# Hybrid block: conformer, short convolution, cross-attention branches, gated merge, squared-ReLU MLP

A Trainium2 kernel in Tile, and a series of changes to it. Each change is traced through the code, then its result is given.

The kernel streams weight rows through `raw` buffers. ScalarE and VectorE split them into a rounded high part `wh` and a remainder `wl`, and TensorE forms three products per term into eight `bank` slots of PSUM. `fetch` runs `LOOK = 4` units ahead of the matmuls, and `between()` pops deferred work from `steps` and `taps` at fixed points of a matmul loop. `block` computes a two-by-two grid of output quarters in `C11` to `C22`; rows named in a pair list go through a scheme with four extra accumulators `P1`, `P6`, `Q5` and `P7`, which `gather` or `gather_add` combines. Large activations share thirteen `t8` slots and small ones the tags of `sm`. Data dependencies between tiles order the engines, and within a tag slots are handed out in the order of first writes.

## The inputs

The reference program's inputs, by name, type and shape:

~~~text
x: float32 [1, 256, 2048]
mem: float32 [1, 256, 2048]
g_mix_pre: float32 [1, 2048]
w_in: float32 [1, 2048, 12288]
conv_a_w: float32 [1, 31, 1024]
conv_a_b: float32 [1, 1024]
ln_a_g: float32 [1, 1024]
ln_a_b: float32 [1, 1024]
w_a_out: float32 [1, 1024, 2048]
conv_b_w: float32 [1, 3, 1024]
w_b_out: float32 [1, 1024, 2048]
g_mem: float32 [1, 2048]
w_kv: float32 [1, 2048, 2048]
w_x_out: float32 [1, 1024, 2048]
w_o: float32 [1, 2048, 2048]
g_mix_post: float32 [1, 2048]
g_mlp_pre: float32 [1, 2048]
w_up: float32 [1, 2048, 8192]
w_down: float32 [1, 8192, 2048]
g_mlp_post: float32 [1, 2048]
~~~

## The kernel

This version passes the check below.

~~~python
from contextlib import ExitStack
import concourse.bass as bass
import concourse.tile as tile
from concourse import mybir
from concourse.masks import make_identity
from concourse._compat import with_exitstack
F32 = mybir.dt.float32
F32R = mybir.dt.float32r
BF16 = mybir.dt.bfloat16
AF = mybir.ActivationFunctionType
ALU = mybir.AluOpType
AX = mybir.AxisListType
P = 128
D = 2048
T = 256
KD = D // P
CH = 1024
NH = 4
HD = 256
FF = 8192
EPS = 1e-6
KA = 31
KB = 3
NC5 = 512
QS = HD ** -0.5
C_AV, C_AG, C_SB, C_SC, C_SX, C_Q, C_G = 0, 1024, 2048, 3072, 4096, 5120, 6144
V_MIX, V_MEM, V_MLP = 0, 16, 32
V_CAB, V_LNG, V_LNB = 48, 56, 64
V_CBW = 72
V_CAW = 96
V_N = 96 + KA * 8
TAPS = 3
X_PAIRS = ((0, 8), (1, 9), (2, 10))
GATES = ((0, 3), (2, 3), (0, 3))
O_PAIRS = ((0, 4), (1, 5), (2, 6))
D_PAIRS = ((0, 4), (1, 5))
TQ = ((0, 0), (1, 0), (0, 1), (1, 1))
LOOK = 4
PRIO = 400
RAW = 6
@with_exitstack
def tile_hybrid_block(ctx, tc, x, head, xT, mem, memT, vecs, w_in, w_a_out, w_b_out, w_kv, w_x_out, w_o,
                      g_mix_post, w_up, w_down, g_mlp_post, out):
    nc = tc.nc
    const = ctx.enter_context(tc.tile_pool(name="const", bufs=1))
    wp = ctx.enter_context(tc.tile_pool(name="wp", bufs=2))
    big = ctx.enter_context(tc.tile_pool(name="big", bufs=13))
    sm = ctx.enter_context(tc.tile_pool(name="sm", bufs=2))
    dram = ctx.enter_context(tc.tile_pool(name="dram", bufs=1, space=bass.MemoryType.DRAM))
    ps = ctx.enter_context(tc.tile_pool(name="ps", bufs=8, space=bass.MemoryType.PSUM))
    uid = [0]
    def name(p):
        uid[0] += 1
        return f"{p}_{uid[0]}"
    def bank():
        return ps.tile([P, 512], F32, tag="bank", name=name("bank"))
    def t8(shape, dt=F32):
        return big.tile(shape, dt, tag="t8", name=name("t8"))
    def t1k(cols=T, bufs=6):
        return sm.tile([P, cols], F32, tag=f"t{cols}", name=name("s"), bufs=bufs)
    def tiny(cols, bufs=12):
        return sm.tile([P, cols], F32, tag=f"tiny{cols}", name=name("y"), bufs=bufs)
    def mm(o, a, b, start, stop):
        nc.tensor.matmul(o, a, b, start=start, stop=stop)
    units = []
    ready = []
    pace = [None]
    def plan(w, row0, col0, nk=KD, sizes=None, gain=None):
        k = 0
        got = []
        for s in sizes or [2] * (nk // 2):
            units.append((w, row0 + k * P, col0, s, None if gain is None else gain + k))
            got.append((len(units) - 1, k, s))
            k += s
        return got
    def plan_rows(w, row0, col0, nk, pairs=(), lead=2, hold=0):
        taken = [k for p in pairs for k in p]
        rows = [("row", k, None) for k in range(nk) if k not in taken]
        parts = [(4 * j + at, what, k, j) for j, (k0, k1) in enumerate(pairs)
                 for what, k, at in (("first", k0, 0), ("second", k1, 1), ("outer", k0, 4.5), ("inner", k0, 6.5))]
        parts = [p[1:] for p in sorted(parts)]
        order, among = rows[:lead], rows[lead:-1]
        for n, p in enumerate(parts):
            while n >= hold and among and (len(among) - 0.5) * (len(parts) - hold) >= (len(rows) - 1 - lead) * (len(parts) - n):
                order.append(among.pop(0))
            order.append(p)
        got = []
        for what, k, j in order + among + rows[-1:]:
            units.append((w, row0 + k * P, col0, (what, j), None))
            got.append((what, k, j, len(units) - 1))
        return got, pairs
    held = {}
    def row_tiles():
        return (wp.tile([P, 2, NC5], F32R, tag="wh", name=name("wh"), bufs=5),
                wp.tile([P, 2, NC5], F32R, tag="wl", name=name("wl"), bufs=5))
    def fetch_row(w, r0, c0, what, j):
        part = slice(0, 2)
        if what == "inner":
            raw = held.pop(("first", j))
            del held["second", j]
        else:
            raw = wp.tile([P, 2, NC5], F32, tag="raw", name=name("raw"), bufs=RAW)
        if what == "outer":
            a, b = held["first", j], held["second", j]
            nc.vector.tensor_tensor(raw[:, 0], a[:, 1], b[:, 0], ALU.add)
            nc.vector.tensor_tensor(raw[:, 1], raw[:, 0], b[:, 1], ALU.add)
        elif what != "inner":
            nc.sync.dma_start(raw, w[r0:r0 + P, c0:c0 + 2 * NC5].rearrange("p (c n) -> p c n", c=2))
            held[what, j] = raw
            if what == "first":
                part = slice(1, 2)
        h, l = row_tiles()
        nc.scalar.copy(h[:, part], raw[:, part])
        pace[0] = nc.vector.tensor_tensor(l[:, part], raw[:, part], h[:, part].bitcast(F32), ALU.subtract).ins
        if what == "first":
            nc.gpsimd.dma_start(raw[:, 1], raw[:, 0], accum_op=ALU.add)
        elif what == "second":
            nc.gpsimd.dma_start(held["first", j][:, 0], raw[:, 0], accum_op=ALU.add)
        ready.append([(h[:, q], l[:, q]) for q in range(2)])
    def fetch_next():
        w, r0, c0, s, gain = units[len(ready)]
        if isinstance(s, tuple):
            return fetch_row(w, r0, c0, *s)
        raw = wp.tile([P, s, NC5], F32, tag="raw", name=name("raw"), bufs=RAW)
        nc.sync.dma_start(raw, w[r0:r0 + s * P, c0:c0 + NC5].rearrange("(k p) n -> p k n", p=P))
        h = wp.tile([P, s, NC5], F32R, tag="wh", name=name("wh"), bufs=5)
        l = wp.tile([P, s, NC5], F32R, tag="wl", name=name("wl"), bufs=5)
        if gain is None:
            nc.scalar.copy(h, raw)
            pace[0] = nc.vector.tensor_tensor(l, raw, h.bitcast(F32), ALU.subtract).ins
        else:
            for j in range(s):
                g = vec[:, gain + j:gain + j + 1]
                nc.scalar.mul(h[:, j, :], raw[:, j, :], g)
                pace[0] = nc.vector.scalar_tensor_tensor(l[:, j, :], raw[:, j, :], g, h[:, j, :].bitcast(F32),
                                                         ALU.mult, ALU.subtract).ins
        parts = [(h[:, j, :], l[:, j, :]) for j in range(s)]
        ready.append(parts)
    def fetch(upto):
        with tc.high_priority(offset=PRIO):
            while len(ready) <= min(upto, len(units) - 1):
                fetch_next()
    taps = []
    steps = []
    def between(ntaps=TAPS):
        if steps:
            steps.pop(0)()
        with tc.issue_after(pace[0]):
            for _ in range(min(ntaps, len(taps))):
                taps.pop(0)()
    def soon():
        return tc.high_priority(offset=2 * PRIO)
    def drain():
        while steps:
            steps.pop(0)()
    def in_unit(u):
        fetch(u + LOOK)
        return ready[u]
    def mm_channels(acc, k0, nk, parts, act, low_first, ts=None):
        lo = 0 if ts is None else ts.start
        both = [b.rearrange("p (h t) -> p h t", h=2) for b in acc]
        both = both if ts is None else [b[:, :, ts] for b in both]
        acts = [act(k0 + j) if ts is None else act(k0 + j)[:, :, ts] for j in range(len(parts))]
        def high():
            for j, (wh, wl) in enumerate(parts):
                for c in range(4):
                    mm(both[c], wh[:, c * P:(c + 1) * P], acts[j], k0 + j == 0 and lo == 0, k0 + j == nk - 1)
        def low():
            for j, (wh, wl) in enumerate(parts):
                for c in range(4):
                    mm(both[c][:, 0], wl[:, c * P:(c + 1) * P], acts[j][:, 0], False, False)
        for part in (low, high) if low_first else (high, low):
            part()
    def channels_first(group, act, nk=KD, late=None):
        acc = [bank() for _ in range(4)]
        turn = {u: (len(group) - n) % 2 == 1 for n, (u, k0, s) in enumerate(group)}
        turn[group[0][0]] = False
        lists = [group]
        if late is not None:
            lag = len(late) // 2
            lists = [group[lag:]]
            for t in range(2):
                for u, k0, s in group[:lag]:
                    w = in_unit(u)
                    mm_channels(acc, k0, nk, w, act, turn[u], slice(t * P, (t + 1) * P))
                    late.pop(0)()
        for u, k0, s in lists[0]:
            w = in_unit(u)
            mm_channels(acc, k0, nk, w, act, turn[u])
            if (k0 + s) % 4 == 0:
                between()
        return acc
    def mm_tokens(b, t, k, nk, wh, wl, a, cs=slice(0, NC5)):
        ts = slice(t * P, (t + 1) * P)
        b = b[:, :cs.stop - cs.start]
        mm(b, a[:, 0, ts], wh[:, cs], k == 0, False)
        mm(b, a[:, 0, ts], wl[:, cs], False, False)
        mm(b, a[:, 1, ts], wh[:, cs], False, k == nk - 1)
    def tokens_first(group, act, nk=KD, late=None, fine=False):
        acc = [bank() for _ in range(3 if fine else 2)]
        parts = [[(acc[0], slice(0, NC5))], [(acc[1], slice(0, NC5))]]
        if fine:
            parts[1] = [(acc[1], slice(0, T)), (acc[2], slice(T, NC5))]
        def do(group, t, parts):
            for u, k0, s in group:
                w = in_unit(u)
                for j in range(s):
                    for b, cs in parts:
                        mm_tokens(b, t, k0 + j, nk, *w[j], act(k0 + j), cs)
        for unit in group if late is None else group[:-4]:
            u, k0, s = unit
            w = in_unit(u)
            for j in range(s):
                for t in range(2):
                    for b, cs in parts[t]:
                        mm_tokens(b, t, k0 + j, nk, *w[j], act(k0 + j), cs)
            if (k0 + s) % 4 == 0:
                between()
        if late is not None:
            for t in range(2):
                do(group[-4:-2], t, parts[t])
                late.pop(0)(acc)
                for part in parts[t]:
                    do(group[-2:], t, [part])
                    late.pop(0)(acc)
        return acc
    def block(rows, act, forms=None, gathered=None):
        todo = []
        rows, pairs = rows
        def tile_of(k, t):
            return lambda: [act(k)[:, i, t * P:(t + 1) * P] for i in range(2)]
        def form(j, i):
            return lambda: [f[:, j, i, :] for f in forms]
        for what, k, j, u in rows:
            if what == "row":
                todo += [(u, f"C{t + 1}{2 - q}", tile_of(k, t), q) for t, q in TQ]
            elif what == "first":
                todo.append((u, "P1", tile_of(k, 0), 1))
            elif what == "second":
                todo += [(u, "C11", tile_of(k, 0), 1), (u, "C12", form(j, 3), 0)]
            elif what == "outer":
                todo += [(u, "P6", form(j, 1), 0), (u, "C21", tile_of(pairs[j][1], 1), 1)]
            else:
                todo += [(u, "Q5", form(j, 0), 1), (u, "P7", form(j, 2), 0)]
        todo[:8] = sorted(todo[:8], key=lambda x: x[1])
        last = {x[1]: i for i, x in enumerate(todo)}
        end = max((i for c, i in last.items() if c[0] != "C"), default=None)
        acc = {}
        for i, (u, c, a, q) in enumerate(todo):
            wh, wl = in_unit(u)[q]
            ah, al = a()
            first = c not in acc
            if first:
                acc[c] = bank()
            mm(acc[c], ah, wh, first, False)
            mm(acc[c], ah, wl, False, False)
            mm(acc[c], al, wh, False, i == last[c])
            if i == end:
                with soon():
                    gathered(acc)
            if i % 8 == 7:
                between()
        return acc
    def t512():
        return sm.tile([P, NC5], F32, tag="u512", name=name("u"), bufs=3)
    def gather(acc, sums):
        p1, u2 = sums(0, 1), t512()
        nc.scalar.copy(p1, acc["P1"])
        nc.vector.tensor_tensor(u2, acc["P6"], p1, ALU.add)
        nc.vector.tensor_tensor(sums(1, 1), acc["P7"], u2, ALU.add)
        nc.vector.tensor_tensor(sums(0, 0), acc["Q5"], u2, ALU.subtract)
        nc.vector.tensor_tensor(sums(1, 0), acc["Q5"], sums(1, 1), ALU.subtract)
    def gather_add(acc, sums):
        p1, u3 = t512(), t512()
        nc.scalar.copy(p1, acc["P1"])
        nc.vector.tensor_tensor(sums(0, 1), acc["P1"], sums(0, 1), ALU.add)
        nc.vector.tensor_tensor(p1, acc["P6"], p1, ALU.add)
        nc.vector.tensor_tensor(u3, acc["P7"], p1, ALU.add)
        nc.vector.tensor_tensor(p1, acc["Q5"], p1, ALU.subtract)
        nc.vector.tensor_tensor(sums(1, 1), sums(1, 1), u3, ALU.add)
        nc.vector.tensor_tensor(u3, acc["Q5"], u3, ALU.subtract)
        nc.vector.tensor_tensor(sums(0, 0), sums(0, 0), p1, ALU.add)
        nc.vector.tensor_tensor(sums(1, 0), sums(1, 0), u3, ALU.add)
    def halves(b, dst):
        t = t1k()
        nc.scalar.copy(t, b[:, T:])
        nc.vector.tensor_tensor(dst, b[:, :T], t, ALU.add)
    def split(src, dst_h, dst_l):
        nc.scalar.copy(dst_h, src)
        nc.vector.tensor_tensor(dst_l, src, dst_h.bitcast(F32), ALU.subtract)
    def pair(tiles):
        return lambda k: tiles[k // 4][:, k % 4]
    g_gate, g_y, g_up, g_dn = {}, {}, {}, {}
    g_q = [plan(w_in, 0, C_Q + i * NC5, sizes=[1, 1] + [2] * 7 if i == 0 else None) for i in range(2)]
    g_k, g_v, g_ag, g_av = [None] * 2, [None] * 2, [None] * 2, [None] * 2
    def plan_conformer(i):
        g_ag[i] = plan(w_in, 0, C_AG + i * NC5)
        g_av[i] = plan(w_in, 0, C_AV + i * NC5)
    plan_conformer(0)
    plan_conformer(1)
    for i in range(2):
        g_k[i] = plan(w_kv, 0, i * NC5)
        g_v[i] = plan(w_kv, 0, CH + i * NC5)
    def lagged(b, w):
        for n in range(2):
            g_gate[b, n] = plan_rows(w_in, 0, C_G + b * D + n * 2 * NC5, KD, X_PAIRS[:GATES[b][n]])
            g_y[b, n] = plan_rows(w, 0, n * 2 * NC5, 8)
    g_sc, g_sx, g_sb = [], [], []
    lagged(2, w_x_out)
    for i in range(2):
        g_sc.append(plan(w_in, 0, C_SC + i * NC5))
        g_sx.append(plan(w_in, 0, C_SX + i * NC5))
        g_sb.append(plan(w_in, 0, C_SB + i * NC5))
    lagged(1, w_b_out)
    lagged(0, w_a_out)
    g_o = [plan_rows(w_o, 0, 0, KD, O_PAIRS, hold=5), None] + [plan(w_o, 0, n * NC5) for n in (2, 3)]
    for blk in range(4):
        for g in range(4):
            g_up[blk, g] = plan(w_up, 0, blk * D + g * NC5, gain=V_MLP)
        for n in range(2):
            if blk < 3 or n == 0:
                g_dn[blk, n] = plan_rows(w_down, blk * D, n * 2 * NC5, KD, D_PAIRS, lead=4)
    for n in (2, 3):
        g_dn[3, n] = plan(w_down, 3 * D, n * NC5)
    vec = const.tile([P, V_N], F32, name="vec")
    ones = const.tile([P, P], F32, name="ones")
    nc.vector.memset(ones, 1.0)
    warm = const.tile([P, 1], F32, name="warm")
    nc.scalar.activation(warm, ones[:, 0:1], AF.Square)
    raws = {}
    def load_T(src, goff, tiles, k0, n):
        if src is head:
            both = t8([P, 1 + T])
            nc.sync.dma_start(both, head)
            raw = both[:, 1:].rearrange("p (k t) -> p k t", k=1)
        else:
            raw = t8([P, n, T])
            nc.sync.dma_start(raw, src[k0 * P:(k0 + n) * P, :].rearrange("(k p) t -> p k t", p=P))
        raws.setdefault(goff, []).append(raw)
        if k0 % 4 == 0:
            tiles.append(t8([P, 4, 2, T], F32R))
        for j in range(n):
            k = k0 + j
            g = both[:, 0:1] if src is head else vec[:, goff + k:goff + k + 1]
            hl = tiles[k // 4][:, k % 4]
            nc.scalar.mul(hl[:, 0, :], raw[:, j, :], g)
            nc.vector.scalar_tensor_tensor(hl[:, 1, :], raw[:, j, :], g, hl[:, 0, :].bitcast(F32),
                                           ALU.mult, ALU.subtract)
    xt, mt = [], []
    load_T(head, V_MIX, xt, 0, 1)
    fetch_next()
    nc.sync.dma_start(vec[:, :V_CAB], vecs[:, :V_CAB])
    fetch_next()
    for k0, n, nf in ((1, 3, 1), (4, 4, 2), (8, 4, 2), (12, 4, 2)):
        load_T(xT, V_MIX, xt, k0, n)
        for _ in range(nf):
            fetch_next()
    xg, mg = pair(xt), pair(mt)
    nc.sync.dma_start(vec[:, V_CAB:], vecs[:, V_CAB:])
    ident = const.tile([P, P], F32, name="ident")
    make_identity(nc, ident)
    mhalf = const.tile([P, 2], F32, name="mhalf")
    nc.gpsimd.memset(mhalf, -0.5)
    mean = [None]
    def rsqrt_mean(ssq, n, cols=2):
        v = tiny(cols)
        mean[0] = nc.vector.tensor_scalar(v, ssq, 1.0 / n, EPS, ALU.mult, ALU.add).ins
        r = tiny(cols)
        nc.gpsimd.tensor_tensor(r, v, mhalf[:, :cols], ALU.pow)
        return r
    def over_partitions(r, dst):
        b = bank()
        for t in range(2):
            dg = t1k(P, bufs=2)
            nc.vector.tensor_scalar(dg, ident, r[:, t:t + 1], None, ALU.mult)
            mm(b[:, t * P:(t + 1) * P], ones, dg, t == 0, t == 1)
        nc.vector.tensor_copy(dst, b[:, :T])
    def square_sum(goff, j, acc):
        raw = raws[goff][j]
        nc.scalar.activation(raw, raw, AF.Square)
        d = t1k() if j else acc
        nc.vector.tensor_reduce(d, raw.rearrange("p k t -> p t k"), AX.X, ALU.add)
        if j:
            nc.vector.tensor_tensor(acc, acc, d, ALU.add)
    def token_rsqrt(acc, n):
        b = bank()
        for t in range(2):
            mm(b[:, t:t + 1], acc[:, t * P:(t + 1) * P], ones[:, 0:1], t == 0, t == 1)
        return rsqrt_mean(b[:, 0:2], n)
    qt, kt, vt, oT, r_of = [None] * 2, [None] * 2, [None] * 2, [None] * 2, {}
    rx_bc = const.tile([P, T], F32, name="rx_bc")
    rm_bc = const.tile([P, T], F32, name="rm_bc")
    qsc = const.tile([P, 2], F32, name="qsc")
    nqsc = const.tile([P, 2], F32, name="nqsc")
    def queries(i, banks):
        qt[i] = t8([P, 4, 2, T], F32R)
        for c, b in enumerate(banks):
            s = t1k()
            halves(b, s)
            split(s, qt[i][:, c, 0, :], qt[i][:, c, 1, :])
    def keys(i, banks):
        kt[i] = t8([P, 4, 2, T], F32R)
        for c, b in enumerate(banks):
            s = t1k()
            halves(b, s)
            s2 = t1k()
            nc.vector.tensor_tensor(s2, s, rm_bc, ALU.mult)
            split(s2, kt[i][:, c, 0, :], kt[i][:, c, 1, :])
    def values(i, banks):
        vt[i] = v = t8([P, 2, 2, NC5], F32R)
        rm = r_of["m"]
        for m_, b in enumerate(banks):
            nc.scalar.mul(v[:, m_, 0, :], b, rm[:, m_:m_ + 1])
            nc.vector.scalar_tensor_tensor(v[:, m_, 1, :], b, rm[:, m_:m_ + 1], v[:, m_, 0, :].bitcast(F32),
                                           ALU.mult, ALU.subtract)
    def stats_x():
        r_of["x"] = rx = token_rsqrt(rx_bc, D)
        nc.vector.tensor_scalar(qsc, rx, QS, None, ALU.mult)
        nc.vector.tensor_scalar(nqsc, rx, -QS, None, ALU.mult)
    def stats_m():
        r_of["m"] = token_rsqrt(rm_bc, D)
    def attention(i, hd):
        st = {}
        def scores():
            sc = bank()
            for t in range(2):
                ts = slice(t * P, (t + 1) * P)
                o = sc[:, t * T:(t + 1) * T]
                for c in range(2):
                    q, kk = qt[i][:, 2 * hd + c], kt[i][:, 2 * hd + c]
                    mm(o, q[:, 0, ts], kk[:, 0], t == 0 and c == 0, False)
                    mm(o, q[:, 0, ts], kk[:, 1], False, False)
                    mm(o, q[:, 1, ts], kk[:, 0], False, t == 1 and c == 1)
            mx = tiny(2)
            nc.vector.tensor_reduce(mx, sc.rearrange("p (t m) -> p t m", t=2), AX.X, ALU.max)
            nb = tiny(2)
            nc.vector.tensor_tensor(nb, mx, nqsc, ALU.mult)
            st["pr"] = pr = t1k(2 * T, bufs=2)
            z = tiny(2)
            for t in range(2):
                nc.scalar.activation(pr[:, t * T:(t + 1) * T], sc[:, t * T:(t + 1) * T], AF.Exp,
                                     bias=nb[:, t:t + 1], scale=qsc[:, t:t + 1], accum_out=z[:, t:t + 1])
            rz = tiny(2)
            nc.vector.reciprocal(rz, z)
            for t in range(2):
                nc.vector.tensor_scalar(pr[:, t * T:(t + 1) * T], pr[:, t * T:(t + 1) * T], rz[:, t:t + 1], None,
                                        ALU.mult)
        def turn():
            pT = bank()
            for t in range(2):
                for m_ in range(2):
                    nc.tensor.transpose(pT[:, m_ * T + t * P:m_ * T + (t + 1) * P],
                                        st["pr"][:, t * T + m_ * P:t * T + (m_ + 1) * P], ident)
            st["pt"] = pt = sm.tile([P, 2, 2, T], F32R, tag="pt", name=name("pt"), bufs=1)
            split(pT.rearrange("p (m t) -> p m t", m=2), pt[:, :, 0, :], pt[:, :, 1, :])
        def mix():
            pt, v = st["pt"], vt[i]
            if hd == 0:
                oT[i] = t8([P, 4, 2, T], F32R)
            banks = []
            for c in range(2):
                b = bank()
                cs = slice((2 * hd + c) * P, (2 * hd + c + 1) * P)
                mm(b, v[:, 0, 0, cs], pt[:, 0], True, False)
                mm(b[:, :T], v[:, 0, 1, cs], pt[:, 0, 0], False, False)
                mm(b[:, :T], v[:, 1, 1, cs], pt[:, 1, 0], False, False)
                mm(b, v[:, 1, 0, cs], pt[:, 1], False, True)
                banks.append(b)
            for c, b in enumerate(banks):
                s = t1k()
                halves(b, s)
                split(s, oT[i][:, 2 * hd + c, 0, :], oT[i][:, 2 * hd + c, 1, :])
        return scores, turn, mix
    a_pad = big.tile([P, 8, KA - 1 + T], F32, tag="apad", name="a_pad", bufs=1)
    nc.gpsimd.memset(a_pad[:, :, 0:KA - 1], 0.0)
    conv = t8([P, 8, T])
    def tap(c, k):
        w = vec[:, V_CAW + k * 8 + c:V_CAW + k * 8 + c + 1]
        src = a_pad[:, c, k:k + T]
        if k == 0:
            nc.vector.tensor_scalar(conv[:, c, :], src, w, vec[:, V_CAB + c:V_CAB + c + 1], ALU.mult, ALU.add)
        else:
            nc.vector.scalar_tensor_tensor(conv[:, c, :], src, w, conv[:, c, :], ALU.mult, ALU.add)
    def conformer_in(i):
        sg = t8([P, 4, T])
        for c, b in enumerate(channels_first(g_ag[i], xg)):
            s = t1k()
            halves(b, s)
            nc.vector.tensor_tensor(s, s, rx_bc, ALU.mult)
            nc.scalar.activation(s, s, AF.Sigmoid)
            nc.vector.tensor_tensor(sg[:, c, :], s, rx_bc, ALU.mult)
        for c, b in enumerate(channels_first(g_av[i], xg)):
            s = t1k()
            halves(b, s)
            nc.vector.tensor_tensor(a_pad[:, i * 4 + c, KA - 1:], s, sg[:, c, :], ALU.mult)
        taps.extend(lambda c=c, k=k: tap(c, k) for k in range(KA) for c in range(4 * i, 4 * i + 4))
    def mem_part(k):
        load_T(memT, V_MEM, mt, 4 * k, 4)
    def sq_x(*parts):
        for j in parts:
            square_sum(V_MIX, j, rx_bc)
    def sq_m(j):
        square_sum(V_MEM, j, rm_bc)
    queries(0, channels_first(g_q[0], xg))
    steps += [lambda: sq_x(0, 1), lambda: sq_x(2, 3), lambda: sq_x(4), stats_x, lambda: over_partitions(r_of["x"], rx_bc),
              lambda: mem_part(0), lambda: mem_part(1), lambda: mem_part(2), lambda: mem_part(3),
              lambda: sq_m(0), lambda: sq_m(1), lambda: sq_m(2), lambda: sq_m(3), stats_m,
              lambda: over_partitions(r_of["m"], rm_bc)]
    queries(1, channels_first(g_q[1], xg))
    conformer_in(0)
    conformer_in(1)
    drain()
    keys(0, channels_first(g_k[0], mg))
    values(0, tokens_first(g_v[0], mg))
    a0, a1 = attention(0, 0), attention(0, 1)
    steps += [lambda: None, a0[0], a1[0], a0[1], a0[2], a1[1], a1[2]]
    keys(1, channels_first(g_k[1], mg))
    values(1, tokens_first(g_v[1], mg))
    drain()
    a0, a1 = attention(1, 0), attention(1, 1)
    steps += [lambda: None, a0[0], a1[0], a0[1], a0[2], a1[1], a1[2]]
    m = [None, None]
    def quarter_sums(tiles, pairs, into):
        n = len(pairs)
        f = t8([P, n, 4, P])
        both = t8([P, 2, n, T])
        for i in range(2):
            k = pairs[0][i]
            hl = tiles[k // 4][:, k % 4:k % 4 + n]
            nc.vector.tensor_tensor(both[:, i], hl[:, :, 0, :].bitcast(F32), hl[:, :, 1, :].bitcast(F32), ALU.add)
        a11, a21, a12, a22 = (both[:, i, :, t * P:(t + 1) * P] for i in range(2) for t in range(2))
        nc.vector.tensor_tensor(f[:, :, 0, :], a21, a22, ALU.subtract)
        nc.vector.tensor_tensor(f[:, :, 1, :], f[:, :, 0, :], a11, ALU.subtract)
        nc.vector.tensor_tensor(f[:, :, 2, :], a11, a21, ALU.subtract)
        nc.vector.tensor_tensor(f[:, :, 3, :], a12, f[:, :, 1, :], ALU.add)
        fh, fl = t8([P, n, 4, P], F32R), t8([P, n, 4, P], F32R)
        split(f, fh, fl)
        into.extend([fh, fl])
    xf, of = [], []
    def gates(b, n):
        s = t8([P, 2, 2, NC5])
        acc = block(g_gate[b, n], xg, xf, lambda acc: gather(acc, lambda t, q: s[:, t, q, :]))
        with soon():
            for t, q in TQ:
                src = acc[f"C{t + 1}{2 - q}"]
                if GATES[b][n]:
                    nc.vector.tensor_tensor(s[:, t, q, :], src, s[:, t, q, :], ALU.add)
                    src = s[:, t, q, :]
                nc.scalar.activation(s[:, t, q, :], src, AF.Sigmoid, scale=r_of["x"][:, t:t + 1])
        return s
    def out_of(b, n, act, s):
        acc = block(g_y[b, n], act)
        if b == 2:
            m[n] = t8([P, 2, 2, NC5])
        for t, q in TQ:
            y, mn, sn = acc[f"C{t + 1}{2 - q}"], m[n][:, q, t, :], s[:, t, q, :]
            if b == 2:
                nc.vector.tensor_tensor(mn, y, sn, ALU.mult)
            else:
                nc.vector.tensor_tensor(sn, y, sn, ALU.mult)
                nc.vector.tensor_tensor(mn, mn, sn, ALU.add)
    def branch(b, act, behind=lambda n: None, amid=lambda n: None):
        for n in range(2):
            s = gates(b, n)
            if n == 0:
                drain()
            amid(n)
            out_of(b, n, act, s)
            behind(2 * n)
            behind(2 * n + 1)
    steps.append(lambda: quarter_sums(xt, X_PAIRS, xf))
    branch(2, pair(oT))
    uT = [None, None]
    for i in range(2):
        cx = t8([P, 4, KB - 1 + T])
        nc.gpsimd.memset(cx[:, :, 0:KB - 1], 0.0)
        for c, b in enumerate(channels_first(g_sc[i], xg)):
            s = t1k()
            halves(b, s)
            nc.vector.tensor_tensor(cx[:, c, KB - 1:], s, rx_bc, ALU.mult)
        for c, b in enumerate(channels_first(g_sx[i], xg)):
            s = t1k()
            halves(b, s)
            nc.vector.tensor_tensor(s, s, rx_bc, ALU.mult)
            nc.vector.tensor_tensor(cx[:, c, KB - 1:], cx[:, c, KB - 1:], s, ALU.mult)
        u = t8([P, 4, T])
        for c in range(4):
            for k in range(KB):
                w = vec[:, V_CBW + k * 8 + i * 4 + c:V_CBW + k * 8 + i * 4 + c + 1]
                if k == 0:
                    nc.vector.tensor_scalar(u[:, c, :], cx[:, c, 0:T], w, None, ALU.mult)
                else:
                    nc.vector.scalar_tensor_tensor(u[:, c, :], cx[:, c, k:k + T], w, u[:, c, :], ALU.mult, ALU.add)
            nc.vector.tensor_tensor(u[:, c, :], u[:, c, :], rx_bc, ALU.mult)
        banks = channels_first(g_sb[i], xg)
        uT[i] = t8([P, 4, 2, T], F32R)
        for c, b in enumerate(banks):
            s = t1k()
            halves(b, s)
            nc.vector.tensor_tensor(s, s, u[:, c, :], ALU.mult)
            split(s, uT[i][:, c, 0, :], uT[i][:, c, 1, :])
    aT = [None, None]
    ln = {}
    def every_channel(v):
        return v.rearrange("p (o t) -> p o t", o=1).broadcast_to([P, 8, T])
    def channel_sum(src):
        ln["s"] = s = t1k()
        nc.vector.tensor_reduce(s, src.rearrange("p c t -> p t c"), AX.X, ALU.add)
    def ln_mean():
        b = bank()
        mm(b[:, :T], ones, ln["s"], True, True)
        mu = t1k()
        nc.vector.tensor_scalar(mu, b[:, :T], 1.0 / CH, None, ALU.mult)
        nc.vector.tensor_tensor(conv, conv, every_channel(mu), ALU.subtract)
    def ln_square():
        sq = t8([P, 8, T])
        nc.scalar.activation(sq, conv, AF.Square)
        channel_sum(sq)
    def ln_var():
        ln["r"] = token_rsqrt(ln["s"], CH)
    def ln_scale():
        bc = t1k()
        over_partitions(ln["r"], bc)
        nc.vector.tensor_tensor(conv, conv, every_channel(bc), ALU.mult)
    def swish():
        sg = t8([P, 8, T])
        for c in range(8):
            g, bb = vec[:, V_LNG + c:V_LNG + c + 1], vec[:, V_LNB + c:V_LNB + c + 1]
            nc.scalar.activation(sg[:, c, :], conv[:, c, :], AF.Sigmoid, bias=bb, scale=g)
            nc.vector.tensor_scalar(conv[:, c, :], conv[:, c, :], g, bb, ALU.mult, ALU.add)
        nc.vector.tensor_tensor(conv, conv, sg, ALU.mult)
    def ln_out(i):
        aT[i] = t8([P, 4, 2, T], F32R)
        split(conv[:, i * 4:(i + 1) * 4, :], aT[i][:, :, 0, :], aT[i][:, :, 1, :])
    branch(1, pair(uT))
    while taps:
        taps.pop(0)()
    steps += [lambda: channel_sum(conv), ln_mean, ln_square, ln_var, ln_scale, swish, lambda: ln_out(0),
              lambda: ln_out(1)]
    merged = [None] * 4
    def turn_merged(n):
        mtile = t8([P, 4, 2, T], F32R)
        for j in range(2):
            b = bank()
            bv = b.rearrange("p (k t) -> p k t", k=2)
            for k in range(2):
                for t in range(2):
                    nc.tensor.transpose(bv[:, k, t * P:(t + 1) * P],
                                        m[n // 2][:, n % 2, t, (2 * j + k) * P:(2 * j + k + 1) * P], ident)
            split(bv, mtile[:, 2 * j:2 * j + 2, 0, :], mtile[:, 2 * j:2 * j + 2, 1, :])
        merged[n] = mtile
    def sums_for_o(n):
        if n == 1:
            steps.append(lambda: quarter_sums(merged, O_PAIRS, of))
    branch(0, lambda k: pair(aT)(k), behind=lambda n: steps.append(lambda: turn_merged(n)), amid=sums_for_o)
    xr, x2 = [], []
    gp = a_pad.rearrange("p c t -> p (c t)")[:, :D]
    nc.sync.dma_start(gp, g_mix_post.partition_broadcast(P))
    for t in range(2):
        xr.append(t8([P, D]))
        nc.sync.dma_start(xr[t], x[t * P:(t + 1) * P, :])
        x2.append(t8([P, D]))
    sso = [const.tile([P, 4], F32, name=f"sso{t}") for t in range(2)]
    ss2 = [const.tile([P, 4], F32, name=f"ss2{t}") for t in range(2)]
    ssf = [const.tile([P, 4 + t], F32, name=f"ssf{t}") for t in range(2)]
    def junk():
        return sm.tile([P, NC5], BF16, tag="junk", name=name("junk"), bufs=2)
    def after_o(n, t, b):
        ns = slice(n * NC5, (n + 1) * NC5)
        nc.scalar.activation(junk(), b, AF.Square, accum_out=sso[t][:, n:n + 1])
        nc.vector.tensor_tensor(x2[t][:, ns], b, gp[:, ns], ALU.mult)
    def row_rsqrt(ss):
        q = tiny(1)
        nc.vector.tensor_reduce(q, ss, AX.X, ALU.add)
        return rsqrt_mean(q, D, cols=1)
    h2 = [t8([P, 4, 2, T], F32R) for _ in range(4)]
    def residual(t):
        ro = row_rsqrt(sso[t])
        for n in range(4):
            ns = slice(n * NC5, (n + 1) * NC5)
            nc.vector.scalar_tensor_tensor(x2[t][:, ns], x2[t][:, ns], ro, xr[t][:, ns], ALU.mult, ALU.add)
    def turn_x2(t, n):
        b = bank()
        bv = b.rearrange("p (k t) -> p k t", k=4)
        ts = slice(t * P, (t + 1) * P)
        for k in range(4):
            kk = n * 4 + k
            nc.tensor.transpose(bv[:, k, :], x2[t][:, kk * P:(kk + 1) * P], ident)
        with soon():
            split(bv, h2[n][:, :, 0, ts], h2[n][:, :, 1, ts])
    def o_part(t, q):
        return x2[t][:, q * NC5:(q + 1) * NC5]
    acc = block(g_o[0], pair(merged), of, lambda acc: gather(acc, o_part))
    for t, q in TQ:
        nc.vector.tensor_tensor(o_part(t, q), acc[f"C{t + 1}{2 - q}"], o_part(t, q), ALU.add)
        after_o(q, t, o_part(t, q))
    for t, b in enumerate(tokens_first(g_o[2], pair(merged))):
        after_o(2, t, b)
    drain()
    def o_0a(acc):
        pass
    def o_0b(acc):
        with soon():
            after_o(3, 0, acc[0])
            residual(0)
    def o_1a(acc):
        turn_x2(0, 0)
        turn_x2(0, 1)
    def o_1b(acc):
        with soon():
            after_o(3, 1, acc[1])
            residual(1)
        turn_x2(0, 2)
        turn_x2(0, 3)
    tokens_first(g_o[3], pair(merged), late=[o_0a, o_0b, o_1a, o_1b])
    turns = [lambda n=n: turn_x2(1, n) for n in range(4)]
    r2 = tiny(2)
    r2_bc = rm_bc
    def stats_2():
        for t in range(2):
            for n in range(4):
                ns = slice(n * NC5, (n + 1) * NC5)
                nc.scalar.activation(junk(), x2[t][:, ns], AF.Square, accum_out=ss2[t][:, n:n + 1])
            q = tiny(1)
            nc.vector.tensor_reduce(q, ss2[t], AX.X, ALU.add)
            v = tiny(1)
            nc.vector.tensor_scalar(v, q, 1.0 / D, EPS, ALU.mult, ALU.add)
            nc.gpsimd.tensor_tensor(r2[:, t:t + 1], v, mhalf[:, :1], ALU.pow)
    gq = a_pad.rearrange("p c t -> p (c t)")[:, :D]
    def load_gq():
        nc.sync.dma_start(gq, g_mlp_post.partition_broadcast(P))
    x2_kept = [dram.tile([P, D], F32, tag=f"x2{t}", name=f"x2_kept{t}") for t in range(2)]
    def keep_x2():
        for t in range(2):
            nc.sync.dma_start(x2_kept[t], x2[t])
    late_rf = []
    acc2 = [t8([P, D]) for _ in range(2)]
    def after_down(blk, n, t, b, c0=0, c1=NC5):
        b = b[:, :c1 - c0]
        ns = slice(n * NC5 + c0, n * NC5 + c1)
        nc.vector.tensor_tensor(acc2[t][:, ns], b, acc2[t][:, ns], ALU.add)
        if blk == 3:
            j = n + (c0 > 0)
            nc.scalar.activation(junk()[:, c0:c1], acc2[t][:, ns], AF.Square, accum_out=ssf[t][:, j:j + 1])
            nc.vector.tensor_tensor(res[t][:, ns], acc2[t][:, ns], gq[:, ns], ALU.mult)
    def finish(t, rf, c0, c1):
        ns = slice(c0, c1)
        nc.vector.scalar_tensor_tensor(res[t][:, ns], res[t][:, ns], rf, x2[t][:, ns], ALU.mult, ALU.add)
        nc.sync.dma_start(out[t * P:(t + 1) * P, ns], res[t][:, ns])
    def down_sums(fd, j, qa, qb):
        s = t512().rearrange("p (i t) -> p i t", i=4)
        nc.vector.tensor_tensor(s[:, 0, :], qa[:, P:], qb[:, P:], ALU.subtract)
        nc.vector.tensor_tensor(s[:, 1, :], s[:, 0, :], qa[:, :P], ALU.subtract)
        nc.vector.tensor_tensor(s[:, 2, :], qa[:, :P], qa[:, P:], ALU.subtract)
        nc.vector.tensor_tensor(s[:, 3, :], qb[:, :P], s[:, 1, :], ALU.add)
        split(s, fd[:, 0, j], fd[:, 1, j])
    for blk in range(4):
        f, kept = [], []
        fd = t8([P, 2, len(D_PAIRS), 4, P], F32R)
        for g in range(4):
            first = blk == 0 and g == 0
            if first:
                steps += [stats_2, lambda: over_partitions(r2, r2_bc), keep_x2, load_gq]
            banks = channels_first(g_up[blk, g], pair(h2),
                                   late=turns if first else None)
            ft = t8([P, 4, 2, T], F32R)
            for c, b in enumerate(banks):
                s = t1k()
                halves(b, s)
                nc.vector.scalar_tensor_tensor(s, s, 0.0, r2_bc, ALU.max, ALU.mult)
                paired = c < len(D_PAIRS)
                q = (sm.tile([P, T], F32, tag="kept", name=name("q"), bufs=len(D_PAIRS)) if g == 0 and paired else t1k())
                nc.vector.tensor_tensor(q, s, s, ALU.mult)
                split(q, ft[:, c, 0, :], ft[:, c, 1, :])
                if g == 0 and paired:
                    kept.append(q)
                elif g == 1 and paired:
                    down_sums(fd, c, kept[c], q)
            f.append(ft)
        if blk == 3:
            res = [t8([P, D]) for _ in range(2)]
            for t in range(2):
                x2[t] = t8([P, D])
                nc.sync.dma_start(x2[t], x2_kept[t])
        forms = [fd[:, i] for i in range(2)]
        for n in range(2 if blk < 3 else 1):
            def part(t, q):
                return acc2[t][:, (2 * n + q) * NC5:(2 * n + q + 1) * NC5]
            acc = block(g_dn[blk, n], pair(f), forms,
                        lambda acc: gather(acc, part) if blk == 0 else gather_add(acc, part))
            for t, q in TQ:
                after_down(blk, 2 * n + q, t, acc[f"C{t + 1}{2 - q}"])
        for n in (2, 3) if blk == 3 else ():
            if n == 3:
                def none(acc):
                    pass
                def d_0(acc):
                    after_down(3, 3, 0, acc[0])
                    rf = row_rsqrt(ssf[0])
                    for n in range(3):
                        finish(0, rf, n * NC5, (n + 1) * NC5)
                    late_rf.append(rf)
                def d_1a(acc):
                    after_down(3, 3, 1, acc[1], 0, T)
                def d_1(acc):
                    after_down(3, 3, 1, acc[2], T, NC5)
                    rf = row_rsqrt(ssf[1])
                    with tc.issue_after(mean[0]):
                        finish(0, late_rf[0], 3 * NC5, D)
                    for c0, c1 in ((0, 256), (256, 768), (768, 1408), (1408, D)):
                        finish(1, rf, c0, c1)
                tokens_first(g_dn[blk, n], pair(f), late=[none, d_0, none, d_1a, d_1], fine=True)
            else:
                for t, b in enumerate(tokens_first(g_dn[blk, n], pair(f))):
                    after_down(blk, n, t, b)
def _layout(inputs):
    import numpy as np
    def arr(n):
        return np.asarray(inputs[n])
    def cols(v):
        return v.reshape(-1, P).T
    x, mem = arr("x")[0], arr("mem")[0]
    caw, cbw = arr("conv_a_w")[0], arr("conv_b_w")[0]
    vecs = np.concatenate(
        [cols(arr("g_mix_pre")[0]), cols(arr("g_mem")[0]), cols(arr("g_mlp_pre")[0]), cols(arr("conv_a_b")[0]),
         cols(arr("ln_a_g")[0]), cols(arr("ln_a_b")[0]), cols(cbw), cols(caw)], axis=1)
    head = np.concatenate([arr("g_mix_pre")[0][:P, None], x.T[:P]], axis=1)
    arrays = {"x": x, "head": head, "xT": x.T, "mem": mem, "memT": mem.T, "vecs": vecs}
    for n in ("w_in", "w_a_out", "w_b_out", "w_kv", "w_x_out", "w_o", "g_mix_post", "w_up", "w_down", "g_mlp_post"):
        arrays[n] = arr(n)[0]
    return {f"in_{n}": np.ascontiguousarray(a) for n, a in arrays.items()}
def kernel(**inputs):
    import concourse.bacc as bacc
    from concourse.bass_utils import run_bass_kernel_spmd
    arrays = _layout(inputs)
    nc = bacc.Bacc("TRN2", target_bir_lowering=False, num_devices=1)
    args = [nc.dram_tensor(n, a.shape, mybir.dt.from_np(a.dtype), kind="ExternalInput").ap()
            for n, a in arrays.items()]
    args.append(nc.dram_tensor("out_0", (T, D), F32, kind="ExternalOutput").ap())
    with tile.TileContext(nc) as tc:
        tile_hybrid_block(tc, *args)
    r = run_bass_kernel_spmd(nc, [arrays], core_ids=[0])
    return r.results[0]["out_0"].reshape(1, T, D)
~~~

## The check

Each version is built for the chip and then run in the instruction-level simulator with its race detector on. The run must end, and the outputs must be finite and agree with the reference within bounds. A version can fail by a data race (a PSUM bank conflict among them), a semaphore race, a deadlock, NaN or inf, wrong values, a read of memory that it has not written, or a refusal by the build. The simulator fills memory that was never written with NaN and refuses most reads of bytes that still belong to an earlier tile. Tile gives a tile its slot at its first write; tiles of one tag take their slots in the order in which the code first writes them, while other ready work may be reordered; a deadlock over slots is found when the kernel is built.

## Change 1, to the kernel above

~~~diff
--- before.py
+++ after.py
@@ -262,7 +262,7 @@
                 between()
         return acc
     def t512():
-        return sm.tile([P, NC5], F32, tag="u512", name=name("u"), bufs=3)
+        return sm.tile([P, NC5], F32, tag="u512", name=name("u"), bufs=2)
     def gather(acc, sums):
         p1, u2 = sums(0, 1), t512()
         nc.scalar.copy(p1, acc["P1"])
@@ -552,13 +552,14 @@
         acc = block(g_y[b, n], act)
         if b == 2:
             m[n] = t8([P, 2, 2, NC5])
-        for t, q in TQ:
-            y, mn, sn = acc[f"C{t + 1}{2 - q}"], m[n][:, q, t, :], s[:, t, q, :]
-            if b == 2:
-                nc.vector.tensor_tensor(mn, y, sn, ALU.mult)
-            else:
-                nc.vector.tensor_tensor(sn, y, sn, ALU.mult)
-                nc.vector.tensor_tensor(mn, mn, sn, ALU.add)
+        with soon():
+            for t, q in TQ:
+                y, mn, sn = acc[f"C{t + 1}{2 - q}"], m[n][:, q, t, :], s[:, t, q, :]
+                if b == 2:
+                    nc.vector.tensor_tensor(mn, y, sn, ALU.mult)
+                else:
+                    nc.vector.tensor_tensor(sn, y, sn, ALU.mult)
+                    nc.vector.tensor_tensor(mn, mn, sn, ALU.add)
     def branch(b, act, behind=lambda n: None, amid=lambda n: None):
         for n in range(2):
             s = gates(b, n)
@@ -753,10 +754,10 @@
         nc.vector.tensor_tensor(s[:, 1, :], s[:, 0, :], qa[:, :P], ALU.subtract)
         nc.vector.tensor_tensor(s[:, 2, :], qa[:, :P], qa[:, P:], ALU.subtract)
         nc.vector.tensor_tensor(s[:, 3, :], qb[:, :P], s[:, 1, :], ALU.add)
-        split(s, fd[:, 0, j], fd[:, 1, j])
+        split(s, fd[0][:, j], fd[1][:, j])
     for blk in range(4):
         f, kept = [], []
-        fd = t8([P, 2, len(D_PAIRS), 4, P], F32R)
+        fd = [t8([P, len(D_PAIRS), 4, P], F32R) for _ in range(2)]
         for g in range(4):
             first = blk == 0 and g == 0
             if first:
@@ -782,11 +783,10 @@
             for t in range(2):
                 x2[t] = t8([P, D])
                 nc.sync.dma_start(x2[t], x2_kept[t])
-        forms = [fd[:, i] for i in range(2)]
         for n in range(2 if blk < 3 else 1):
             def part(t, q):
                 return acc2[t][:, (2 * n + q) * NC5:(2 * n + q + 1) * NC5]
-            acc = block(g_dn[blk, n], pair(f), forms,
+            acc = block(g_dn[blk, n], pair(f), fd,
                         lambda acc: gather(acc, part) if blk == 0 else gather_add(acc, part))
             for t, q in TQ:
                 after_down(blk, 2 * n + q, t, acc[f"C{t + 1}{2 - q}"])
~~~

The change cuts `u512` from three buffers to two, wraps the loop of `out_of` in `soon()`, and makes `fd` two `t8` tiles in place of one. Two things are to be checked: whether the thirteen `t8` slots serve both `fd` tiles beside `h2`, `acc2`, `f`, `x2` and `res`, and whether two `u512` slots suffice for `gather_add` and `down_sums`.

In block 0 the `t8` tiles are first written in the order `f[0]`, `f[1]`, `fd[0]`, `fd[1]`, `f[2]`, `f[3]`. With four `h2` and two `x2` that makes 12. `acc2[0]` takes the thirteenth slot, and `acc2[1]` follows an `x2`, whose last readers (`turn_x2`, `stats_2`, `keep_x2`) are traced with `g_up[0, 0]`. Later blocks need four `h2`, two `acc2`, four `f` and two `fd`, which is 12, and the older `f` and `fd` end with matmuls earlier in the code. In block 3 `h2` ends with `g_up[3, 3]`; two `x2`, two `res`, two `acc2`, four `f` and two `fd` are 12 again. Thirteen slots serve.

`gather_add` first writes `p1`, then `u3`, and finishes with those two; `gather` takes only `u2`. Each `s` of `down_sums` is released by its own `split`, and the `u512` tiles before it end in earlier code. No holder waits on a later `u512` tile.

`soon()` alters priority only: the products still follow the accumulators they read, and `mn` follows `sn`.

Verdict: it passes the check.

Result: the version passed the check.

## Change 2, to the kernel above

~~~diff
--- before.py
+++ after.py
@@ -33,7 +33,7 @@
 X_PAIRS = ((0, 8), (1, 9), (2, 10))
 GATES = ((0, 3), (2, 3), (0, 3))
 O_PAIRS = ((0, 4), (1, 5), (2, 6))
-D_PAIRS = ((0, 4), (1, 5))
+D_PAIRS = ((0, 4), (1, 5), (2, 6))
 TQ = ((0, 0), (1, 0), (0, 1), (1, 1))
 LOOK = 4
 PRIO = 400
@@ -262,7 +262,7 @@
                 between()
         return acc
     def t512():
-        return sm.tile([P, NC5], F32, tag="u512", name=name("u"), bufs=3)
+        return sm.tile([P, NC5], F32, tag="u512", name=name("u"), bufs=2)
     def gather(acc, sums):
         p1, u2 = sums(0, 1), t512()
         nc.scalar.copy(p1, acc["P1"])
@@ -753,10 +753,10 @@
         nc.vector.tensor_tensor(s[:, 1, :], s[:, 0, :], qa[:, :P], ALU.subtract)
         nc.vector.tensor_tensor(s[:, 2, :], qa[:, :P], qa[:, P:], ALU.subtract)
         nc.vector.tensor_tensor(s[:, 3, :], qb[:, :P], s[:, 1, :], ALU.add)
-        split(s, fd[:, 0, j], fd[:, 1, j])
+        split(s, fd[0][:, j], fd[1][:, j])
     for blk in range(4):
         f, kept = [], []
-        fd = t8([P, 2, len(D_PAIRS), 4, P], F32R)
+        fd = [t8([P, len(D_PAIRS), 4, P], F32R) for _ in range(2)]
         for g in range(4):
             first = blk == 0 and g == 0
             if first:
@@ -782,11 +782,10 @@
             for t in range(2):
                 x2[t] = t8([P, D])
                 nc.sync.dma_start(x2[t], x2_kept[t])
-        forms = [fd[:, i] for i in range(2)]
         for n in range(2 if blk < 3 else 1):
             def part(t, q):
                 return acc2[t][:, (2 * n + q) * NC5:(2 * n + q + 1) * NC5]
-            acc = block(g_dn[blk, n], pair(f), forms,
+            acc = block(g_dn[blk, n], pair(f), fd,
                         lambda acc: gather(acc, part) if blk == 0 else gather_add(acc, part))
             for t, q in TQ:
                 after_down(blk, 2 * n + q, t, acc[f"C{t + 1}{2 - q}"])
~~~

The change adds a third pair to `D_PAIRS`, cuts `u512` from three buffers to two, and makes `fd` two `t8` tiles in place of one. Two things are to be checked: whether the pools fit in SBUF with three `kept` slots and two `u512` slots, and whether the thirteen `t8` slots serve both `fd` tiles beside the other live tiles.

A `t8` slot is 8192 bytes, the size of `[P, 4, 2, T]`. Each `fd` tile is now 3 × 4 × 128 × 4 = 6144 bytes, so `big` stays at 13 × 8 KiB plus 8.94 KiB for `a_pad`, 112.94 KiB. In `sm` the tags take 6 (`t256`), 1 (`t128`), 4 (`t512`), 0.75 (tiny), 4 (`pt`), 4 (`u512`), 2 (`junk`) and 3 (`kept`), 24.75 KiB. `wp` takes 64 and `const` 4.66. The sum is 206.34 KiB, within the 208 KiB that the Trainium skill's page "SBUF — State Buffer" leaves usable.

Block 0 holds four `h2`, two `x2`, four `f` and two `fd`, which is 12; `acc2[0]` is the thirteenth and `acc2[1]` follows an `x2`, finished within `g_up[0, 0]`. Later blocks replace `x2` by `acc2` and stay at 12. In block 3 two `x2` and two `res` come in the code after the last reads of `h2`, and with `acc2`, `f` and `fd` make 12 again.

Two `u512` slots carry `p1` and `u3` of `gather_add`, and each `s` of `down_sums` ends with its own `split`. Rows 2 and 6 are channel 2 of `g == 0` and of `g == 1`, so `down_sums(fd, c, kept[c], q)` pairs the right rows.

Verdict: it passes the check.

Result: the version passed the check.

## Change 3, on top of change 1

~~~diff
--- before.py
+++ after.py
@@ -262,7 +262,7 @@
                 between()
         return acc
     def t512():
-        return sm.tile([P, NC5], F32, tag="u512", name=name("u"), bufs=2)
+        return sm.tile([P, NC5], F32, tag="u512", name=name("u"), bufs=3)
     def gather(acc, sums):
         p1, u2 = sums(0, 1), t512()
         nc.scalar.copy(p1, acc["P1"])
@@ -754,10 +754,10 @@
         nc.vector.tensor_tensor(s[:, 1, :], s[:, 0, :], qa[:, :P], ALU.subtract)
         nc.vector.tensor_tensor(s[:, 2, :], qa[:, :P], qa[:, P:], ALU.subtract)
         nc.vector.tensor_tensor(s[:, 3, :], qb[:, :P], s[:, 1, :], ALU.add)
-        split(s, fd[0][:, j], fd[1][:, j])
+        split(s, fd[:, 0, j], fd[:, 1, j])
     for blk in range(4):
         f, kept = [], []
-        fd = [t8([P, len(D_PAIRS), 4, P], F32R) for _ in range(2)]
+        fd = t8([P, 2, len(D_PAIRS), 4, P], F32R)
         for g in range(4):
             first = blk == 0 and g == 0
             if first:
@@ -783,10 +783,11 @@
             for t in range(2):
                 x2[t] = t8([P, D])
                 nc.sync.dma_start(x2[t], x2_kept[t])
+        forms = [fd[:, i] for i in range(2)]
         for n in range(2 if blk < 3 else 1):
             def part(t, q):
                 return acc2[t][:, (2 * n + q) * NC5:(2 * n + q + 1) * NC5]
-            acc = block(g_dn[blk, n], pair(f), fd,
+            acc = block(g_dn[blk, n], pair(f), forms,
                         lambda acc: gather(acc, part) if blk == 0 else gather_add(acc, part))
             for t, q in TQ:
                 after_down(blk, 2 * n + q, t, acc[f"C{t + 1}{2 - q}"])
~~~

The change returns `u512` to three buffers and makes `fd` one `t8` tile again, read through `forms`, while `out_of` keeps its `soon()`. Two things are to be checked: whether the views `fd[:, 0, j]`, `fd[:, 1, j]` and `forms` name the same data for `down_sums` and `block`, and whether the pools fit in SBUF with three `u512` slots.

`split(s, fd[:, 0, j], fd[:, 1, j])` writes the high parts of pair `j` at index 0 and the remainders at index 1. `forms = [fd[:, i] for i in range(2)]` keeps those two halves in that order, each `[P, 2, 4, P]`. In `block`, `form(j, i)` reads `f[:, j, i, :]` from each, so `ah` is `fd[:, 0, j, i]` and `al` is `fd[:, 1, j, i]`, the quarter sum that `down_sums` wrote at `s[:, i, :]`. The views name the same data.

With two pairs the single `fd` tile is 2 × 2 × 4 × 128 × 4 = 8192 bytes, exactly one `t8` slot, so `big` is 13 × 8 + 8.94 = 112.94 KiB. `sm` holds 6 + 1 + 4 + 0.75 + 4 + 2 KiB for its other tags, 6 for three `u512` slots and 2 for two `kept` slots, which is 25.75. `wp` is 64 and `const` 4.66. The sum, 207.34 KiB, lies under the usable 208. Each block also needs one `t8` slot fewer than with two `fd` tiles.

Verdict: it passes the check.

Result: the version passed the check.

## Change 4, to the kernel above

~~~diff
--- before.py
+++ after.py
@@ -33,7 +33,7 @@
 X_PAIRS = ((0, 8), (1, 9), (2, 10))
 GATES = ((0, 3), (2, 3), (0, 3))
 O_PAIRS = ((0, 4), (1, 5), (2, 6))
-D_PAIRS = ((0, 4), (1, 5))
+D_PAIRS = ((0, 4), (1, 5), (2, 6))
 TQ = ((0, 0), (1, 0), (0, 1), (1, 1))
 LOOK = 4
 PRIO = 400
~~~

The change adds a third pair, `(2, 6)`, to `D_PAIRS` and leaves everything else as printed. Two things are to be checked: whether the six `raw` buffers serve the tiles that `held` keeps for three pairs, and whether the pools fit in SBUF with the sizes that `fd` and `kept` take from `len(D_PAIRS)`.

In `plan_rows` the parts of pair `j` sit at 4j, 4j + 1, 4j + 4.5 and 4j + 6.5. Pair `j`'s `"inner"` precedes the `"first"` of pair `j + 2` at 4j + 8, so at most two pairs are open. The fullest moment is an `"outer"`: two raws of its own pair, the `"first"` of the next pair and the tile it writes itself, four of the six `raw` buffers. `"inner"` takes no new buffer. `held` is served.

`fd = t8([P, 2, len(D_PAIRS), 4, P], F32R)` now has 2 × 3 × 4 × 128 × 4 = 12288 bytes per partition. All thirteen slots of a tag take the size of its largest tile, so `t8` grows from 104 to 156 KiB, and `big` with `a_pad` to 164.94 KiB. The Trainium skill's page "SBUF — State Buffer" gives 208 KiB usable; `const` takes 4.66 and `wp` 64, which leaves 139.34. `big` does not fit.

The third `kept` slot also brings `sm` to 26.75 KiB, too much even beside the old `big`, but `sm` stands after `big` in the code.

Verdict: the build refuses it.

Result: the version was refused by the build.

~~~text
ValueError: Not enough space for pool "big" with 164.9375 kb per partition, max_allocated=0 in MemoryType.SB. There was 139.1875 kb per partition left
  Pool allocated at kernel.py:47
  line 841, in kernel: tile_hybrid_block(tc, *args)
~~~

## Change 5, on top of change 1

This one passes the check and is taken as given; a later change starts from it.

~~~diff
--- before.py
+++ after.py
@@ -33,7 +33,7 @@
 X_PAIRS = ((0, 8), (1, 9), (2, 10))
 GATES = ((0, 3), (2, 3), (0, 3))
 O_PAIRS = ((0, 4), (1, 5), (2, 6))
-D_PAIRS = ((0, 4), (1, 5))
+D_PAIRS = ((0, 4), (1, 5), (2, 6))
 TQ = ((0, 0), (1, 0), (0, 1), (1, 1))
 LOOK = 4
 PRIO = 400
@@ -313,7 +313,7 @@
         g_sb.append(plan(w_in, 0, C_SB + i * NC5))
     lagged(1, w_b_out)
     lagged(0, w_a_out)
-    g_o = [plan_rows(w_o, 0, 0, KD, O_PAIRS, hold=5), None] + [plan(w_o, 0, n * NC5) for n in (2, 3)]
+    g_o = [plan_rows(w_o, 0, 0, KD, O_PAIRS, hold=8), None] + [plan(w_o, 0, n * NC5) for n in (2, 3)]
     for blk in range(4):
         for g in range(4):
             g_up[blk, g] = plan(w_up, 0, blk * D + g * NC5, gain=V_MLP)
~~~

## Change 6, on top of change 2

~~~diff
--- before.py
+++ after.py
@@ -262,7 +262,7 @@
                 between()
         return acc
     def t512():
-        return sm.tile([P, NC5], F32, tag="u512", name=name("u"), bufs=2)
+        return sm.tile([P, NC5], F32, tag="u512", name=name("u"), bufs=3)
     def gather(acc, sums):
         p1, u2 = sums(0, 1), t512()
         nc.scalar.copy(p1, acc["P1"])
@@ -313,7 +313,7 @@
         g_sb.append(plan(w_in, 0, C_SB + i * NC5))
     lagged(1, w_b_out)
     lagged(0, w_a_out)
-    g_o = [plan_rows(w_o, 0, 0, KD, O_PAIRS, hold=5), None] + [plan(w_o, 0, n * NC5) for n in (2, 3)]
+    g_o = [plan_rows(w_o, 0, 0, KD, O_PAIRS, hold=8), None] + [plan(w_o, 0, n * NC5) for n in (2, 3)]
     for blk in range(4):
         for g in range(4):
             g_up[blk, g] = plan(w_up, 0, blk * D + g * NC5, gain=V_MLP)
@@ -690,6 +690,7 @@
             split(bv, h2[n][:, :, 0, ts], h2[n][:, :, 1, ts])
     def o_part(t, q):
         return x2[t][:, q * NC5:(q + 1) * NC5]
+    steps.insert(0, lambda: None)
     acc = block(g_o[0], pair(merged), of, lambda acc: gather(acc, o_part))
     for t, q in TQ:
         nc.vector.tensor_tensor(o_part(t, q), acc[f"C{t + 1}{2 - q}"], o_part(t, q), ALU.add)
~~~

The change returns `u512` to three buffers, raises `hold` from 5 to 8 for `g_o[0]`, and puts an empty step at the front of `steps` before that block. Two things are to be checked: whether the pools fit in SBUF with three `u512` and three `kept` slots, and whether `turn_merged(3)` can get its `bank` slots without waiting on work that must follow it.

`sm` takes 6 KiB for `t256`, 1 for `t128`, 4 for `t512`, 0.75 for the tiny tags, 4 for `pt`, 2 for `junk`, 6 for three `u512` slots and, with three pairs, 3 for `kept`: 26.75 KiB. Before it stand `const` with 4.66, `wp` with 64 and `big` with 13 × 8 + 8.94 = 112.94, together 181.60. The Trainium skill's page "SBUF — State Buffer" leaves 208 KiB usable, so 26.40 remain. `sm` does not fit.

The second place holds a fault too. `between()` now runs `turn_merged(3)` after entry 23, when `C11` to `C22`, `P1`, `P6`, `Q5` and `P7` hold all eight banks. The `C` banks need rows that read `merged[3]`; the others need `gather`, whose first write of `x2[0]` stands behind `merged[3]` in the `t8` order.

That circle lies in the schedule, which is made while `with tile.TileContext(nc) as tc:` is left. The pools belong to `ctx` inside `tile_hybrid_block`, which ends earlier, so the missing space is met first.

Verdict: the build refuses it.

Result: the version was refused by the build.

~~~text
ValueError: Not enough space for pool "sm" with 26.75 kb per partition, max_allocated=0 in MemoryType.SB. There was 26.25 kb per partition left
  Pool allocated at kernel.py:48
  line 841, in kernel: tile_hybrid_block(tc, *args)
~~~

## Change 7, on top of change 5

~~~diff
--- before.py
+++ after.py
@@ -313,7 +313,7 @@
         g_sb.append(plan(w_in, 0, C_SB + i * NC5))
     lagged(1, w_b_out)
     lagged(0, w_a_out)
-    g_o = [plan_rows(w_o, 0, 0, KD, O_PAIRS, hold=8), None] + [plan(w_o, 0, n * NC5) for n in (2, 3)]
+    g_o = [plan_rows(w_o, 0, 0, KD, O_PAIRS, hold=5), None] + [plan(w_o, 0, n * NC5) for n in (2, 3)]
     for blk in range(4):
         for g in range(4):
             g_up[blk, g] = plan(w_up, 0, blk * D + g * NC5, gain=V_MLP)
~~~

The change returns `hold` from 8 to 5 for `g_o[0]`, so that single rows are mixed among the paired parts earlier. Two things are to be checked: whether `merged[2]` and `merged[3]` are set before the earlier rows that read them are traced, and whether the `bank` slots serve `turn_merged` beside the eight accumulators of `block`.

With `hold=5` the order of `g_o[0]` is rows 3 and 7, six paired parts, then row 8 at entries 18 to 21, row 9 from 23, row 10 from 29, row 11 from 35 and row 12 from 41. `steps` holds `turn_merged(2)` and `turn_merged(3)`, and `between()` pops them after entries 7 and 15. `merged[2]`, read by rows 8 to 11, is set 11 entries before its first reader; `merged[3]`, read by rows 12 to 15, is set before 41.

The accumulators open as four `C` in entries 0 to 7, `P1` at 8, `P6` at 12, `Q5` at 16, `P7` at 17. Between them stand two banks of `turn_merged(2)` after 7 and two of `turn_merged(3)` after 15. Four `C`, two transposed banks, `P1` and `P6` are eight. The second pair of transposed banks waits for the `split` into `merged[2]`, and `Q5` and `P7` wait for the `split` into `merged[3]`. Both chains start at `m[1]`, which `out_of(0, 1)` has finished, and neither contains an accumulator's release.

Verdict: it passes the check.

Result: the version passed the check.

## Change 8, to the kernel above

~~~diff
--- before.py
+++ after.py
@@ -262,7 +262,7 @@
                 between()
         return acc
     def t512():
-        return sm.tile([P, NC5], F32, tag="u512", name=name("u"), bufs=3)
+        return sm.tile([P, NC5], F32, tag="u512", name=name("u"), bufs=2)
     def gather(acc, sums):
         p1, u2 = sums(0, 1), t512()
         nc.scalar.copy(p1, acc["P1"])
~~~

The change cuts the buffers of the `u512` tag from three to two. Two things are to be checked: whether `gather_add`, which keeps `p1` and `u3` live together, never needs a third `u512` slot to finish, and whether each `s` of `down_sums` can get a slot without waiting on work that depends on it.

`gather_add` first writes `p1` with `nc.scalar.copy(p1, acc["P1"])` and `u3` with the addition of `acc["P7"]` and `p1`. Its later instructions write only `p1`, `u3` and the `sums` slices of `acc2`, which already exist. It therefore holds two `u512` slots and asks for no third. `gather` uses `u2` alone, since its `p1` is a slice of `sums`.

In `down_sums` four VectorE instructions fill `s`, and its last readers are the two instructions of `split`, into `fd`. With two pairs there are two such tiles per block. In blocks 1 to 3 they follow the `u512` tiles of the preceding block's `gather` or `gather_add`, which read accumulators fed by that block's own `f` and `fd`; nothing there depends on the new `s`.

The `split` needs a `t8` slot for `fd`. Four `h2`, two `acc2`, two new `f` and `fd` are nine of thirteen, and the old `f` and `fd` leave with matmuls earlier in the code. Each `s` thus ends without any later `u512` tile.

Verdict: it passes the check.

Result: the version passed the check.
